# A change to a kernel

A Trainium2 kernel in raw Bass. Each change is traced through the code before it is run; then its result is given, and at the end why.

## The inputs

From the reference program:

~~~python
D_MODEL = 2048
BATCH = 1
SEQ = 256
DEPTH = 2
N_EVEN = (DEPTH + 1) // 2
N_ODD = DEPTH // 2
RMS_EPS = 1e-6
HG_HEADS = 8
HG_KDIM = 128
HG_VDIM = D_MODEL // 2 // HG_HEADS
HG_CHUNK = 64
HG_K_TOTAL = HG_HEADS * HG_KDIM
HG_V_TOTAL = HG_HEADS * HG_VDIM
SB_HEADS = 8
SB_HEAD_DIM = D_MODEL // 2 // SB_HEADS
SB_BLOCK = 128
SB_TOTAL = SB_HEADS * SB_HEAD_DIM
AB_SIZES = (HG_K_TOTAL, HG_K_TOTAL, HG_V_TOTAL, HG_V_TOTAL, SB_TOTAL, SB_TOTAL, SB_TOTAL)
AB_IN_DIM = sum(AB_SIZES)
AB_SPLITS = tuple(int(v) for v in np.cumsum(AB_SIZES)[:-1])
MIX_WIDTH = HG_V_TOTAL + SB_TOTAL
POOL_WINDOWS = (2, 4, 8, 16)
N_POOL_GROUPS = len(POOL_WINDOWS)
POOL_GROUP = D_MODEL // N_POOL_GROUPS
FFN_HIDDEN = -(-8 * D_MODEL // (3 * 256)) * 256
kernel_name = 'hgrn2_stickbreak_pool_hybrid'
_drawn_inputs = setup_inputs
def setup_inputs(seed: int = 0) -> dict:
    key = jax.random.key(seed)
    ks = jax.random.split(key, 14)
    f32 = jnp.float32
    nrm = lambda k, shape, fan_in: jax.random.normal(k, shape, f32) * (fan_in ** -0.5)
    return {
        'x': jax.random.normal(ks[0], (BATCH, SEQ, D_MODEL), f32),
        'mix_norm': 1.0 + 0.02 * jax.random.normal(ks[1], (DEPTH, D_MODEL), f32),
        'ffn_norm': 1.0 + 0.02 * jax.random.normal(ks[2], (DEPTH, D_MODEL), f32),
        'final_norm': 1.0 + 0.02 * jax.random.normal(ks[3], (D_MODEL,), f32),
        'ab_w_in': nrm(ks[4], (N_EVEN, D_MODEL, AB_IN_DIM), D_MODEL),
        'lb_logits': 0.1 * jax.random.normal(ks[5], (N_EVEN + 1, HG_K_TOTAL), f32),
        'hg_out_norm': 1.0 + 0.02 * jax.random.normal(ks[6], (N_EVEN, HG_VDIM), f32),
        'ab_w_out': nrm(ks[7], (N_EVEN, MIX_WIDTH, D_MODEL), MIX_WIDTH),
        'pool_w': nrm(ks[8], (N_ODD, N_POOL_GROUPS, POOL_GROUP, POOL_GROUP), POOL_GROUP),
        'pool_scale': 1.0 + 0.02 * jax.random.normal(ks[9], (N_ODD, D_MODEL), f32),
        'ffn_w_gate': nrm(ks[10], (DEPTH, D_MODEL, FFN_HIDDEN), D_MODEL),
        'ffn_w_up': nrm(ks[11], (DEPTH, D_MODEL, FFN_HIDDEN), D_MODEL),
        'ffn_w_down': nrm(ks[12], (DEPTH, FFN_HIDDEN, D_MODEL), FFN_HIDDEN),
    }
def setup_inputs(seed=0):
    import zlib
    import numpy as np
    out = dict(_drawn_inputs(seed))
    spreads = {}
    factors = {'mix_norm': 2.741,
     'ffn_norm': 3.272,
     'final_norm': 2.939,
     'lb_logits': 8.0,
     'hg_out_norm': 6.301,
     'pool_scale': 4.78}
    for name, (base, spread) in spreads.items():
        noise = np.random.default_rng([zlib.crc32(name.encode()), seed]).standard_normal(out[name].shape)
        drawn = base * np.exp(spread * noise) if base else spread * noise
        out[name] = __import__('jax').numpy.asarray(drawn.astype(out[name].dtype))
    for name, factor in factors.items():
        out[name] = (out[name] * factor).astype(out[name].dtype)
    return out
~~~

## The kernel

This version passes the check below. Parts that the changes do not touch are left out, as marked.

~~~python
from contextlib import ExitStack, contextmanager
import concourse.bass as bass
from concourse import mybir
F32 = mybir.dt.float32
F32R = mybir.dt.float32r
U32 = mybir.dt.uint32
ALU = mybir.AluOpType
ACT = mybir.ActivationFunctionType
AX = mybir.AxisListType
P = 128
TOKENS = 256
D = 2048
DT = D // P
FFN = 5632
HEADS = 8
PAIRS = HEADS // 2
EPS = 1e-6
RING = 4
COLS = 256
DEPTH = 8
SLOT = DEPTH * COLS
QA, FA, IA, GA, QB, KB, VB = (1024 * n for n in range(7))
UNITS = (4, 4, 3)
WIDE = 512
WINDOWS = (2, 4, 8, 16)
GROUPS = len(WINDOWS)
SPILL = 16
HG_LINKS = 30
LEVELS = 7
S_V, J_V = (0, 12), (0, 5)
S_QK, J_QK = (4, 8, 16, 20), (1, 3, 6, 8)
HG_SLOTS, HG_JOBS = 8, 4
S_HG, J_HG = 24, 10
X_HG = 2 * PAIRS
S_OUTB, J_OUTB = S_HG + HG_SLOTS * PAIRS, J_HG + HG_JOBS * PAIRS
S_OUTA, J_OUTA = S_OUTB + 8, J_OUTB + 4
UNIT_ALL = sum(UNITS)
FFN_SLOTS = 8 * UNIT_ALL + 4 * UNIT_ALL
FFN_JOBS = 2 * UNIT_ALL + 4 * len(UNITS)
S_FFN0, J_FFN0 = S_OUTA + 8, J_OUTA + 4
S_POOL, J_POOL = S_FFN0 + FFN_SLOTS, J_FFN0 + FFN_JOBS
S_FFN1, J_FFN1 = S_POOL + GROUPS, J_POOL + GROUPS
SLOTS, JOBS = S_FFN1 + FFN_SLOTS, J_FFN1 + FFN_JOBS
T_OUT, T_H0 = 0, 4
T_POOL = T_H0 + UNIT_ALL
T_MIX = T_POOL + 4
T_H1 = T_MIX + 4
T_HIDDEN = (T_H0, T_H1)
N_MIX0, N_FFN0, N_MIX1, N_FFN1, N_FINAL = range(5)
V_MIX, V_FFN, V_LB, V_HGN, V_ALL = 0, 32, 64, 80, 81
def ffn_groups(s0, j0):
    out, u = [], 0
    for n in UNITS:
        out.append((s0, j0, u, n))
        s0, j0, u = s0 + 12 * n, j0 + 2 * n + 4, u + n
    return out
class Count:
    def __init__(self, base, stride=0, i=0):
        self.base, self.stride, self.i = base, stride, i
    def __add__(self, k):
        return Count(self.base + k, self.stride, self.i)
    def times(self, k):
        return Count(self.base * k, self.stride * k, self.i)
    def lap(self):
        return Count(self.base // RING, self.stride // RING, self.i)
    @property
    def place(self):
        assert self.stride % RING == 0
        return self.base % RING
    @property
    def parity(self):
        assert self.stride % 2 == 0
        return self.base % 2
    @property
    def value(self):
        return self.base + self.i * self.stride if self.stride else self.base
def need(eng, semaphore, count):
    v = count.value if isinstance(count, Count) else count
    if not (isinstance(v, int) and v <= 0):
        eng.wait_ge(semaphore, v)
class Chain:
    def __init__(self, eng, sem):
        self.eng, self.sem, self.base, self.n, self.used = eng, sem, 0, 0, 0
    def link(self, ins):
        ins.then_inc(self.sem, 1)
        self.n += 1
    def settle(self):
        self.eng.wait_ge(self.sem, self.base + self.n)
    @contextmanager
    def loop(self, first, end, per):
        start = self.base + self.n
        with self.eng.Fori(first, end) as i:
            self.base, self.n = i * per + (start - first * per), 0
            yield i
            assert self.n == per, f"{self.n} links in a loop's body"
        self.base, self.n = start + (end - first) * per, 0
def one(tile):
    v = tile.value if isinstance(tile, Count) else tile
    return slice(v, v + 1) if isinstance(v, int) else bass.ds(v, 1)
def both(tile):
    v = tile.value
    return slice(v, v + 2) if isinstance(v, int) else bass.ds(v, 2)
def tiles_of(p):
    return both(p.times(2))
def trunk(nc, x, mix_norm, ffn_norm, final_norm, ab_w_in, lb_logits, hg_out_norm, ab_w_out,
          pool_w, pool_scale, w_gate, w_up, w_down, out):
    with ExitStack() as ctx:
        def sb(name, shape, dt=F32):
            return ctx.enter_context(nc.sbuf_tensor(name, shape, dt))
        def sem(name):
            return ctx.enter_context(nc.semaphore(name))
        def semaphores(name, n):
            return [sem(f"{name}{i}") for i in range(n)]
# ... lines 114 to 119 left out
        ident = sb("ident", [P, P])
        ones = sb("ones", [P, P])
        vecs = sb("vecs", [P, V_ALL])
        vrows = sb("vrows", [P, P])
# ... lines 124 to 135 left out
        def pair(a):
            return work[:, a:a + 512].rearrange("p (c t) -> p c t", c=2)
# ... lines 138 to 160 left out
        main = ctx.enter_context(nc.psum_tensor("main", [P, 4, 512], F32))
        aux = ctx.enter_context(nc.psum_tensor("aux", [P, 4, 512], F32))
        def start_bank(n):
            return (main if n < 4 else aux)[:, n % 4, :].rearrange("p (c t) -> p c t", c=2)
        def bank(job):
            return main[:, 2 * job.parity:2 * job.parity + 2, :]
# ... lines 167 to 174 left out
        vec_T = sem("vec_T")
        vecs_ready = sem("vecs_ready")
        lb_diff = sem("lb_diff")
        lb_ready = sem("lb_ready")
        h_hi = sem("h_hi")
# ... lines 180 to 191 left out
        row_rstd = sem("row_rstd")
# ... lines 193 to 196 left out
        h_ready = sem("h_ready")
# ... lines 198 to 210 left out
        w_T = sem("w_T")
        sb_pv = sem("sb_pv")
        z_done = sem("z_done")
        level_done = sem("level_done")
        diag_done = sem("diag_done")
        hg_pv = sem("hg_pv")
        hg_mean = sem("hg_mean")
        out_stored = sem("out_stored")
        dve_chain = sem("dve_chain")
        vec_loaded = sem("vec_loaded")
        pool_chain = sem("pool_chain")
        turned = sem("turned")
        turn_hi = sem("turn_hi")
        turn_taken = sem("turn_taken")
        sq_done = sem("sq_done")
        row_sum = sem("row_sum")
        gate_sig = sem("gate_sig")
        hid_made = sem("hid_made")
        x_mixed = sem("x_mixed")
# ... lines 230 to 237 left out
        def _(sp):
            x_rows = x[0].rearrange("(h p) d -> p h d", p=P)
            def load_x(c):
                sp.dma_start(xn[:, :, WIDE * c:WIDE * (c + 1)], x_rows[:, :, WIDE * c:WIDE * (c + 1)]
                             ).then_inc(x_loaded[c], 16)
            def load(s, src, depth):
                need(sp, lo_ready, s + (1 - RING))
                size = depth * src.shape[-1]
                dst = raw[:, s.place, 0:size].rearrange("p (k c) -> p k c", k=depth)
                sp.dma_start(dst, src).then_inc(raw_loaded[s.place], 16)
            def block_rows(w, row, depth, col):
                return w[row:row + depth * P, bass.ds(col, COLS)].rearrange("(k p) c -> p k c", p=P)
            def wide_rows(w, row, col, depth=4):
                return w[row:row + depth * P, col:col + WIDE].rearrange("(k p) c -> p k c", p=P)
            def first_half(a):
                return raw[:, 0, 1024 * a:1024 * (a + 1)].rearrange("p (k c) -> p k c", k=2)
            load_x(0)
            sp.dma_start(first_half(0), wide_rows(ab_w_in[0], 0, VB, 2)).then_inc(raw_first, 16)
            load_x(1)
            sp.dma_start(first_half(1), wide_rows(ab_w_in[0], 2 * P, VB, 2)).then_inc(raw_loaded[0], 16)
            load(Count(1), wide_rows(ab_w_in[0], WIDE, VB), 4)
            for k in (2, 3):
                load_x(k)
                load(Count(k), wide_rows(ab_w_in[0], WIDE * k, VB), 4)
            for v in range(2):
                if v == 1:
                    for k in range(4):
                        load(Count(S_V[v] + k), wide_rows(ab_w_in[0], WIDE * k, VB + WIDE * v), 4)
                for p in (2 * v, 2 * v + 1):
                    for n, part in enumerate((QB, KB)):
                        for half in range(2):
                            load(Count(S_QK[p] + 2 * n + half),
                                 block_rows(ab_w_in[0], 1024 * half, DEPTH, part + COLS * p), DEPTH)
            with sp.Fori(1, PAIRS + 1) as p:
                for n, part in enumerate((FA, QA, IA, GA)):
                    for half in range(2):
                        load(Count(S_HG + 2 * n + half - HG_SLOTS, HG_SLOTS, p),
                             block_rows(ab_w_in[0], 1024 * half, DEPTH, p * COLS + (part - COLS)), DEPTH)
            for s0, row in ((S_OUTB, 1024), (S_OUTA, 0)):
                for m in range(4):
                    for i in range(2):
                        load(Count(s0 + 2 * m + i), wide_rows(ab_w_out[0], row + WIDE * i, WIDE * m), 4)
            sp.wait_ge(hg_out, PAIRS)
            sp.dma_start(across, pool_scale[0].partition_broadcast(P)).then_inc(scale_loaded, 16)
            for layer, s_ffn in enumerate((S_FFN0, S_FFN1)):
                if layer == 1:
                    for g in range(GROUPS):
                        load(Count(S_POOL + g), pool_w[0, g].rearrange("(k p) c -> p k c", p=P), 4)
                for s0, j0, u0, n in ffn_groups(s_ffn, 0):
# ... lines 287 to 295 left out
                    if layer == 1 and u0 == 0:
                        sp.wait_ge(job_emptied, J_POOL + GROUPS)
                        sp.dma_start(across, final_norm.partition_broadcast(P)).then_inc(final_loaded, 16)
            for h in range(2):
                for n, (a, b) in enumerate(((0, 3 * WIDE), (3 * WIDE, D))):
                    sp.wait_ge(out_scaled[2 * h + n], 1)
                    sp.dma_start(out[0, h * P:(h + 1) * P, a:b], xn[:, h, a:b]).then_inc(out_stored, 16)
            sp.wait_ge(out_stored, 4 * 16)
        @block.gpsimd
        def _(pool):
# ... lines 306 to 356 left out
            for g in range(GROUPS):
                for at, width in tiles:
                    m = window[:, g, at:at + P]
                    nc.gpsimd.tensor_tensor(m, m, ident[:], ALU.subtract).then_inc(windows_made, 1)
        @block.scalar
        def _(sc):
            def copy(out_, in_):
                return nc.scalar.copy(out_, in_)
            def split(s):
                need(sc, raw_loaded[s.place], (s.lap() + 1).times(16))
                need(sc, slot_used, s + (1 - RING))
                copy(hi[:, s.place, :], raw[:, s.place, :]).then_inc(hi_ready, 1)
            def take_cross(s, job):
                need(sc, slot_used, s + 1)
                need(sc, job_emptied, job)
                copy(cross[:], bank(job)[:, :, TOKENS:]).then_inc(cross_ready, 1)
            def sigmoid(out_, in_, scale=1.0):
                return nc.scalar.activation(out_, in_, ACT.Sigmoid, scale=scale)
            def root(out_, in_, scale):
                return nc.scalar.activation(out_, in_, ACT.Sqrt, bias=eps[:, 0:1], scale=scale)
            for src, at, n in ((mix_norm.rearrange("l (t p) -> (l t) p", p=P), V_MIX, 32),
                               (ffn_norm.rearrange("l (t p) -> (l t) p", p=P), V_FFN, 32),
                               (lb_logits.rearrange("l (t p) -> (l t) p", p=P), V_LB, 16),
                               (hg_out_norm, V_HGN, 1)):
                sc.dma_start(vrows[at:at + n, :], src).then_inc(vec_loaded, 16)
            sc.wait_ge(vec_T, 1)
            copy(vecs[:], aux[:, 3, 0:V_ALL]).then_inc(vecs_ready, 1)
            sc.wait_ge(vecs_ready, 1)
            def h_hi_of(c):
                sc.wait_ge(x_T, c + 1)
                for d in range(4):
                    ins = nc.scalar.mul(act[:, 4 * c + d, 0, :], start_bank(2 * c + d // 2)[:, d % 2, :],
                                        vecs[:, V_MIX + 4 * c + d:V_MIX + 4 * c + d + 1])
                ins.then_inc(h_hi, 1)
            h_hi_of(0)
            sc.wait_ge(raw_first, 16)
            copy(hi[:, 0, 0:1024], raw[:, 0, 0:1024]).then_inc(hi_first, 1)
            h_hi_of(1)
            sc.wait_ge(raw_loaded[0], 16)
            copy(hi[:, 0, 1024:], raw[:, 0, 1024:]).then_inc(hi_ready, 1)
            split(Count(1))
            h_hi_of(2)
            split(Count(2))
            h_hi_of(3)
            split(Count(3))
            for h in range(2):
                if h == 0:
                    for c in range(4):
                        sc.wait_ge(x_loaded[c], 16)
                else:
                    sc.wait_ge(row_sq, 1)
                nc.scalar.activation(junk, xn[:, h, :], ACT.Square, accum_out=rows[:, h:h + 1]).then_inc(row_sq, 1)
            sc.wait_ge(ident_made, 1)
            sc.wait_ge(row_sq, 2)
            root(rows, rows, 1.0 / D).then_inc(row_rms, 1)
            sc.wait_ge(lb_diff, 1)
            sigmoid(lbs[:, 0, :], lbs[:, 1, :]).then_inc(lb_ready, 1)
            def sb_after(s):
                for p in range(PAIRS):
                    done = S_QK[p] + 4
                    if s == done:
                        if p == 0:
                            sc.wait_ge(pads_made, 1)
                            sc.wait_ge(z_scale_made, 2)
                        sc.wait_ge(z_done, p + 1)
                        sigmoid(sg2[:, :, 0:P], aux[:, 1:3, 0:P], z_scale[:, 0, 0:1])
                        sigmoid(sg2[:, :, P + 1:W2 - 1], aux[:, 1:3, P:3 * P], z_scale[:, 0, 1:2])
                        sigmoid(kp2[:, :, 0:P], aux[:, 1:3, 0:P], z_scale[:, 1, 0:1])
                        sigmoid(kp2[:, :, P + 1:W2 - 1], aux[:, 1:3, P:3 * P], z_scale[:, 1, 1:2]).then_inc(sb_sig, 1)
                    if s == done + 2:
                        sc.wait_ge(w_T, p + 1)
                        copy(att_sb, aux[:, 1:3, 0:3 * P]).then_inc(wt_ready, 1)
                    if s == done + 3:
                        sc.wait_ge(sb_pv, p + 1)
                        copy(mid[:, 8 + 2 * p:10 + 2 * p, 0, :], aux[:, 3, :].rearrange("p (h t) -> p h t", h=2)
                             ).then_inc(sb_hi, 1)
            for v in range(2):
                for c in range(4):
                    split(Count(S_V[v] + c + RING))
                    sb_after(S_V[v] + c)
                for p in (2 * v, 2 * v + 1):
                    for j in range(4):
                        s = S_QK[p] + j
                        if j % 2:
                            take_cross(Count(s), Count(J_QK[p] + j // 2))
                        split(Count(s + RING))
                        sb_after(s)
            def hg_own(p, j):
# ... lines 445 to 457 left out
            def hg_last(p, j):
                if j == 0:
                    need(sc, level_done, p.times(LEVELS + 1) + (LEVELS + 1))
                    copy(att_cross, aux[:, 2, 0:2 * P].rearrange("p (h t) -> p h t", h=2)).then_inc(cross_att, 1)
                if j == 1:
                    need(sc, hg_pv, p + 1)
# ... lines 464 to 468 left out
                if j == 3:
                    need(sc, hg_o, p + 1)
                    copy(mid[:, tiles_of(p), 0, :], xl[0]).then_inc(hg_hi, 1)
            for j in range(HG_SLOTS):
                hg_own(Count(0), j)
# ... lines 474 to 478 left out
            def take_hi(k, dst, gain):
                sc.wait_ge(turned, k + 1)
                if gain is None:
                    copy(dst, aux[:, 2:4, :].rearrange("p b (d t) -> p (b d) t", t=TOKENS)).then_inc(turn_hi, 1)
                    return
                for d in range(4):
                    ins = nc.scalar.mul(dst[:, d, :], aux[:, 2 + d // 2, (d % 2) * TOKENS:(d % 2 + 1) * TOKENS],
                                        vecs[:, gain + d:gain + d + 1])
                ins.then_inc(turn_hi, 1)
            def take_hidden(layer, u, u_local):
                take_hi(T_HIDDEN[layer] + u, mid[:, 4 * u_local:4 * u_local + 4, 0, :], None)
            def take_x(k, m, gain):
                take_hi(k, act[:, 4 * m:4 * m + 4, 0, :], gain + 4 * m)
            def square(norm, m):
                for h in range(2):
                    need(sc, sq_done, 8 * (norm - 1) + 2 * m + h)
                    nc.scalar.activation(squares, xn[:, h, WIDE * m:WIDE * (m + 1)], ACT.Square,
                                         accum_out=ssq[:, h, m:m + 1]).then_inc(sq_done, 1)
            def row_root(norm):
                sc.wait_ge(row_sum, norm)
                root(norms[:, norm, :], norms[:, norm, :], 1.0 / D).then_inc(row_rms, 1)
# ... lines 500 to 509 left out
            def gate_root(s, job, u):
                sc.wait_ge(slot_used, s + 1)
                for h in range(2):
                    norm = N_FFN0 if job < J_FFN1 else N_FFN1
                    sigmoid(sig[:, h, :], bank(Count(job))[:, h, :], norms[:, norm, h:h + 1]).then_inc(gate_sig, 1)
            for layer, (s_ffn, j_ffn) in enumerate(((S_FFN0, J_FFN0), (S_FFN1, J_FFN1))):
# ... lines 516 to 526 left out
                for g, (s0, j0, u0, n) in enumerate(ffn_groups(s_ffn, j_ffn)):
                    for i in range(n):
                        first = u0 + i == 0
                        for b in range(8):
                            s = s0 + 8 * i + b
                            if b == 3:
                                if first:
                                    sc.wait_ge(row_rstd, 2 * layer + 2)
                                gate_root(s, j0 + 2 * i, u0 + i)
                            split(Count(s + RING))
# ... lines 537 to 561 left out
            row_root(N_FINAL)
            sc.wait_ge(row_rstd, N_FINAL + 1)
            sc.wait_ge(x_gained, 3)
            nc.scalar.mul(xn[:, 1, 0:3 * WIDE], xn[:, 1, 0:3 * WIDE],
                          norms[:, N_FINAL, 1:2]).then_inc(out_scaled[2], 1)
        @block.vector
        def _(ve):
            V = nc.vector
            chain = Chain(ve, dve_chain)
            def mul(out_, a, b):
                return V.tensor_tensor(out_, a, b, ALU.mult)
            def split(s):
                need(ve, hi_ready, s + 1)
                V.tensor_tensor(lo[:, s.place, :], raw[:, s.place, :], hi[:, s.place, :].bitcast(F32),
                                ALU.subtract).then_inc(lo_ready, 1)
            def empty(out_, s, job, crosses):
                need(ve, cross_ready, crosses + 1)
                V.tensor_tensor(out_, bank(job)[:, :, 0:TOKENS], cross[:], ALU.add).then_inc(job_emptied, 1)
            def divide(a, job):
                need(ve, job_emptied, job + 1)
                mul(a, a, rstd2).then_inc(divided, 1)
            def add_residual(s, job, m):
                need(ve, slot_used, s + 1)
                xs = xn[:, :, WIDE * m:WIDE * (m + 1)]
                V.tensor_tensor(xs, xs, bank(job), ALU.add).then_inc(job_emptied, 1)
            def h_lo(c):
                ve.wait_ge(h_hi, c + 1)
                for d in range(4):
                    ins = V.scalar_tensor_tensor(act[:, 4 * c + d, 1, :], start_bank(2 * c + d // 2)[:, d % 2, :],
                                                 vecs[:, V_MIX + 4 * c + d:V_MIX + 4 * c + d + 1],
                                                 act[:, 4 * c + d, 0, :].bitcast(F32), ALU.mult, ALU.subtract)
                    if d < 3:
                        chain.link(ins)
                ins.then_inc(h_ready, 1)
            h_lo(0)
            ve.wait_ge(hi_first, 1)
            V.tensor_tensor(lo[:, 0, 0:1024], raw[:, 0, 0:1024], hi[:, 0, 0:1024].bitcast(F32),
                            ALU.subtract).then_inc(lo_first, 1)
            h_lo(1)
            ve.wait_ge(hi_ready, 1)
            V.tensor_tensor(lo[:, 0, 1024:], raw[:, 0, 1024:], hi[:, 0, 1024:].bitcast(F32),
                            ALU.subtract).then_inc(lo_ready, 1)
            split(Count(1))
            h_lo(2)
            split(Count(2))
            h_lo(3)
            split(Count(3))
            V.tensor_tensor(lbs[:, 1, :], vecs[:, V_LB:V_LB + HEADS], vecs[:, V_LB + HEADS:V_LB + 2 * HEADS],
                            ALU.subtract).then_inc(lb_diff, 1)
            ve.wait_ge(row_rms, 1)
            V.reciprocal(rows, rows).then_inc(row_rstd, 1)
            ve.wait_ge(row_rstd, 1)
            for h in range(2):
                V.tensor_scalar(diag[:, h, :], ident[:], rows[:, h:h + 1], None, ALU.mult).then_inc(diag_ready, 1)
            for n, sign in enumerate((1.0, -1.0)):
                V.tensor_scalar(z_scale[:, n, :], rows, sign * float(P) ** -0.5, None, ALU.mult
                                ).then_inc(z_scale_made, 1)
            def sb_after(s):
                for p in range(PAIRS):
                    done = S_QK[p] + 4
                    if s == done:
                        ve.wait_ge(sb_sig, p + 1)
                        for at in (0, P + 1 + P):
                            a, b = kp2[:, :, at:at + P], sg2[:, :, at:at + P]
                            chain.link(V.tensor_tensor(a, a, tri[:, 1:2, :].to_broadcast((P, 2, P)), ALU.max))
                            chain.link(V.tensor_tensor(b, b, tri[:, 0:1, :].to_broadcast((P, 2, P)), ALU.mult))
                        chain.settle()
                        chain.link(V.tensor_tensor_scan(cum[:, ::-1], kp[:, ::-1], reset[:, ::-1], 0.0,
                                                        ALU.mult, ALU.add))
                        chain.settle()
                        mul(sg[:, 0:2 * W2 - 1], sg[:, 0:2 * W2 - 1], cum[:, 1:2 * W2]).then_inc(w_ready, 1)
                    if s == done + 3:
                        ve.wait_ge(sb_hi, p + 1)
                        V.tensor_tensor(mid[:, 8 + 2 * p:10 + 2 * p, 1, :],
                                        aux[:, 3, :].rearrange("p (h t) -> p h t", h=2),
                                        mid[:, 8 + 2 * p:10 + 2 * p, 0, :].bitcast(F32), ALU.subtract).then_inc(sb_out, 1)
            def keep_values(dst, s, job, width):
                need(ve, slot_used, s + 1)
                for n in range(2):
                    ins = V.tensor_scalar(dst[:, :, n, :],
                                          bank(job)[:, n, 0:width].rearrange("p (h v) -> p h v", v=P),
                                          rows[:, n:n + 1], None, ALU.mult)
                    if n == 0:
                        chain.link(ins)
                ins.then_inc(job_emptied, 1)
            for v in range(2):
                for c in range(4):
                    s = S_V[v] + c
                    if c == 3:
                        ve.wait_ge(row_rstd, 1)
                        need(ve, sb_pv, 2 * v)
                        keep_values(values, Count(s), Count(J_V[v]), WIDE)
                    split(Count(s + RING))
                    sb_after(s)
                for p in (2 * v, 2 * v + 1):
                    for j in range(4):
                        s = S_QK[p] + j
                        job, crosses = Count(J_QK[p] + j // 2), Count(2 * p + j // 2)
                        if j == 1:
                            need(ve, z_done, p)
                            empty(q, Count(s), job, crosses)
                        if j == 3:
                            if p == 0:
                                ve.wait_ge(rstd_bc, 1)
                                chain.link(V.tensor_copy(rstd[:], aux[:, 3, 0:TOKENS]))
                                ve.wait_ge(lb_ready, 1)
                                chain.link(V.tensor_scalar(lbs[:, 1, :], lbs[:, 0, :], -1.0, 1.0, ALU.mult, ALU.add))
                                chain.settle()
                            empty(k, Count(s), job, crosses)
# ... lines 671 to 673 left out
            def halves(a, lv):
                return a.rearrange("p h (n two j) -> p (h n) two j", two=2, j=1 << lv)
            def level(p, lv):
                h, n = 1 << lv, TOKENS >> lv
                X, Q, K, A, B = (halves(a, lv) for a in (xl[lv % 2], q, k, pre, suf))
                need(ve, level_done, p.times(LEVELS + 1) + (lv - 1))
                chain.link(mul(X[:, :, 0, :], K[:, :, 0, :], B[:, :, 0, :]))
                if lv > 0:
                    chain.settle()
                mul(X[:, :, 1, :], Q[:, :, 1, :], A[:, :, 1, :]).then_inc(x_level, 1)
                if lv > 1:
                    keep_level(lv - 2)
# ... lines 686 to 690 left out
            def keep_level(lv):
                h = 1 << lv
                o = att_own.rearrange("p g (n two j) -> p g n two j", two=2, j=h)[:, :, :, 1, :]
                m = lmask[:, lv:lv + 1, :].rearrange("p a (n j) -> p a n j", j=h).to_broadcast((P, 4, 64 // h, h))
                d = aux[:, 1 + lv % 2, 0:4 * 64].rearrange("p (g n j) -> p g n j", g=4, j=h)
                V.copy_predicated(o, m.bitcast(U32), d).then_inc(level_kept, 1)
            def hg_own(p, j):
                s, job = p.times(HG_SLOTS) + (S_HG + j), p.times(HG_JOBS) + (J_HG + j // 2)
                if j == 1:
# ... lines 700 to 710 left out
                    chain.settle()
                    V.tensor_scalar(k, pre, -1.0, 1.0, ALU.mult, ALU.add).then_inc(f_ready, 1)
                elif j == 3:
                    empty(xl[1], s, job, p.times(3) + (X_HG + 1))
# ... lines 715 to 719 left out
                    need(ve, q_sig, p + 1)
                    mul(q, q, xl[1]).then_inc(q_ready, 1)
                    need(ve, q_ready, p + 1)
                elif j == 5:
# ... lines 724 to 734 left out
                elif j == 7:
# ... lines 736 to 740 left out
                    need(ve, g_sig, p + 1)
                    mul(gate, gate, vT).then_inc(g_ready, 1)
                elif j == 4:
                    need(ve, f_ready, p + 1)
# ... lines 745 to 755 left out
            def hg_last(p, j):
# ... lines 757 to 771 left out
                if j == 3:
                    need(ve, hg_hi, p + 1)
                    V.tensor_tensor(mid[:, tiles_of(p), 1, :], xl[0], mid[:, tiles_of(p), 0, :].bitcast(F32),
                                    ALU.subtract).then_inc(hg_out, 1)
            for j in range(HG_SLOTS):
                hg_own(Count(0), j)
# ... lines 778 to 785 left out
            def take_lo(k, dst, gain):
                ve.wait_ge(turn_hi, k + 1)
                if gain is None:
                    V.tensor_tensor(dst[:, :, 1, :], aux[:, 2:4, :].rearrange("p b (d t) -> p (b d) t", t=TOKENS),
                                    dst[:, :, 0, :].bitcast(F32), ALU.subtract).then_inc(turn_taken, 1)
                    return
                for d in range(4):
# ... lines 793 to 799 left out
            def take_hidden(layer, u, u_local):
                take_lo(T_HIDDEN[layer] + u, mid[:, 4 * u_local:4 * u_local + 4, :, :], None)
            def take_x(k, m, gain):
                take_lo(k, act[:, 4 * m:4 * m + 4, :, :], gain + 4 * m)
            def sum_rows(norm):
                ve.wait_ge(sq_done, 8 * norm)
                V.tensor_reduce(norms[:, norm, :], ssq[:], AX.X, ALU.add).then_inc(row_sum, 1)
            def invert(norm):
                ve.wait_ge(row_rms, norm + 1)
                V.reciprocal(norms[:, norm, :], norms[:, norm, :]).then_inc(row_rstd, 1)
            def gate_out(job, u, norm):
                for h in range(2):
                    ve.wait_ge(gate_sig, 2 * u + h + 1)
                    ins = V.scalar_tensor_tensor(hid[:, h, :], bank(job)[:, h, :], norms[:, norm, h:h + 1],
                                                 sig[:, h, :], ALU.mult, ALU.mult)
                    if h == 0:
                        chain.link(ins)
                ins.then_inc(job_emptied, 1)
            def up_out(s, job, norm):
                need(ve, slot_used, s + 1)
                need(ve, job_emptied, job)
                chain.settle()
                for h in range(2):
                    ins = V.scalar_tensor_tensor(hid[:, h, :], bank(job)[:, h, :], norms[:, norm, h:h + 1],
                                                 hid[:, h, :], ALU.mult, ALU.mult)
                    if h == 0:
                        chain.link(ins)
                ins.then_inc(job_emptied, 1)
            def keep_z(g):
                s, job = Count(S_POOL + g), Count(J_POOL + g)
                need(ve, slot_used, s + 1)
                need(ve, mix_done, g - 1)
                for h in range(2):
                    ins = V.scalar_tensor_tensor(zt[g % 2][:, h, :], bank(job)[:, h, :],
                                                 norms[:, N_MIX1, h:h + 1], across[:, WIDE * g:WIDE * (g + 1)],
                                                 ALU.mult, ALU.mult)
                    if h == 0:
                        chain.link(ins)
                ins.then_inc(job_emptied, 1)
            def mix_in(g):
                ve.wait_ge(mix_done, g + 1)
                xs = xn[:, :, WIDE * g:WIDE * (g + 1)]
                V.tensor_tensor(xs, xs, aux[:, 0:2, :], ALU.add).then_inc(x_mixed, 1)
# ... lines 843 to 857 left out
            for layer, (s_ffn, j_ffn) in enumerate(((S_FFN0, J_FFN0), (S_FFN1, J_FFN1))):
                norm = (N_FFN0, N_FFN1)[layer]
                if layer == 1:
                    ve.wait_ge(scale_loaded, 16)
                    for g in range(GROUPS):
# ... lines 863 to 868 left out
                        else:
                            sum_rows(N_MIX1)
                            invert(N_MIX1)
                            ve.wait_ge(row_rstd, N_MIX1 + 1)
                            keep_z(g)
                            split(Count(S_POOL + g + RING))
                            take_x(T_POOL + 3, 3, V_MIX + DT)
                for g, (s0, j0, u0, n) in enumerate(ffn_groups(s_ffn, j_ffn)):
                    for i in range(n):
                        first = u0 + i == 0
                        for b in range(8):
                            s = s0 + 8 * i + b
                            if b == 3:
                                if first:
                                    invert(norm)
                                    ve.wait_ge(row_rstd, norm + 1)
                                gate_out(Count(j0 + 2 * i), UNIT_ALL * layer + u0 + i, norm)
                            if b == 7:
# ... lines 887 to 921 left out
            invert(N_FINAL)
            ve.wait_ge(row_rstd, N_FINAL + 1)
            ve.wait_ge(x_gained, 3)
            chain.settle()
            V.tensor_scalar(xn[:, 0, 0:3 * WIDE], xn[:, 0, 0:3 * WIDE], norms[:, N_FINAL, 0:1], None,
                            ALU.mult).then_inc(out_scaled[0], 1)
            ve.wait_ge(job_emptied, JOBS)
            for h in range(2):
                xs = xn[:, h, 3 * WIDE:]
                V.scalar_tensor_tensor(xs, xs, norms[:, N_FINAL, h:h + 1], across[:, 3 * WIDE:],
                                       ALU.mult, ALU.mult).then_inc(out_scaled[2 * h + 1], 1)
        @block.tensor
        def _(pe):
            mm = nc.tensor.matmul
            def slot(s, job, rhs, k0, depth, first, last):
                if first:
                    need(pe, job_emptied, job + (-1))
                need(pe, lo_ready, s + 1)
                for c in range(2):
                    for n in range(depth):
                        at = n * COLS + c * P
                        mm(bank(job)[:, c, :], hi[:, s.place, at:at + P], rhs[:, k0 + n, :, :],
                           start=(first and n == 0), stop=False)
                        ins = mm(bank(job)[:, c, TOKENS:], lo[:, s.place, at:at + P], rhs[:, k0 + n, 0, :],
                                 start=False, stop=(last and n == depth - 1))
                ins.then_inc(slot_used, 1)
            def turn(out_, in_):
                return nc.tensor.transpose(out_, in_, ident[:])
            def turn_x(c):
                pe.wait_ge(x_loaded[c], 16)
                for d in range(4):
                    for h in range(2):
                        ins = turn(start_bank(2 * c + d // 2)[:, d % 2, h * P:(h + 1) * P],
                                   xn[:, h, (4 * c + d) * P:(4 * c + d + 1) * P])
                ins.then_inc(x_T, 1)
            def weigh(o, v0, v1, a00, a01, a11):
                mm(o[:, 0:P], v0, a00, start=True, stop=False)
                mm(o[:, P:2 * P], v0, a01, start=False, stop=False)
                return mm(o[:, P:2 * P], v1, a11, start=False, stop=True)
            def sb_after(s):
                for p in range(PAIRS):
                    done = S_QK[p] + 4
                    if s == done:
                        pe.wait_ge(divided, p + 1)
                        for h in range(2):
                            mm(aux[:, 1 + h, 0:P], q[:, h, 0:P], k[:, h, 0:P], start=True, stop=True)
                            ins = mm(aux[:, 1 + h, P:3 * P], q[:, h, P:], k[:, h, :], start=True, stop=True)
                        ins.then_inc(z_done, 1)
                    if s == done + 2:
                        pe.wait_ge(w_ready, p + 1)
                        for h in range(2):
                            for n, at in enumerate((0, P + 1, 2 * P + 1)):
                                ins = turn(aux[:, 1 + h, n * P:(n + 1) * P], sg2[:, h, at:at + P])
                        ins.then_inc(w_T, 1)
                    if s == done + 3:
                        pe.wait_ge(wt_ready, p + 1)
                        pe.wait_ge(job_emptied, J_V[p // 2] + 1)
                        need(pe, sb_out, p)
                        for h in range(2):
                            v0, v1 = (values[:, 2 * (p % 2) + h, n, :] for n in range(2))
                            ins = weigh(aux[:, 3, h * TOKENS:(h + 1) * TOKENS], v0, v1,
                                        *(att[:, h, n, :] for n in range(3)))
                        ins.then_inc(sb_pv, 1)
            def wide(s, job, lhs, k0, first, last):
                if first:
                    need(pe, job_emptied, job - 1)
                pe.wait_ge(hi_ready, s + 1)
                at = s % RING
                for c in range(2):
                    for h in range(2):
                        o = bank(Count(job))[:, h, :]
                        for n in range(4):
                            w_hi = hi[:, at, n * WIDE:(n + 1) * WIDE]
                            mm(o, lhs[:, k0 + n, c, h * P:(h + 1) * P], w_hi,
                               start=(first and c == 0 and n == 0), stop=False)
                pe.wait_ge(lo_ready, s + 1)
                for h in range(2):
                    o = bank(Count(job))[:, h, :]
                    for n in range(4):
                        w_lo = lo[:, at, n * WIDE:(n + 1) * WIDE]
                        ins = mm(o, lhs[:, k0 + n, 0, h * P:(h + 1) * P], w_lo, start=False,
                                 stop=(last and n == 3))
                ins.then_inc(slot_used, 1)
            def wide_tiles(s, job, lhs, k0, tiles):
                at = s % RING
                for n in tiles:
                    w_hi, w_lo = (a[:, at, n * WIDE:(n + 1) * WIDE] for a in (hi, lo))
                    for h in range(2):
                        o = bank(Count(job))[:, h, :]
                        t_hi, t_lo = (lhs[:, k0 + n, c, h * P:(h + 1) * P] for c in range(2))
                        mm(o, t_hi, w_hi, start=(n == 0), stop=False)
                        mm(o, t_hi, w_lo, start=False, stop=False)
                        ins = mm(o, t_lo, w_hi, start=False, stop=False)
                return ins
            def natural(s, job, k0, first, last):
# ... lines 1017 to 1019 left out
                for n in range(DEPTH):
                    w_hi, w_lo = (a[:, s.place, n * COLS:(n + 1) * COLS] for a in (hi, lo))
                    for h in range(2):
                        o = bank(job)[:, h, 0:COLS]
                        t_hi, t_lo = (act[:, k0 + n, c, h * P:(h + 1) * P] for c in range(2))
                        mm(o, t_hi, w_hi, start=(first and n == 0), stop=False)
                        mm(o, t_hi, w_lo, start=False, stop=False)
                        ins = mm(o, t_lo, w_hi, start=False, stop=(last and n == DEPTH - 1))
                ins.then_inc(slot_used, 1)
            pe.wait_ge(ident_made, 1)
            turn_x(0)
            pe.wait_ge(vec_loaded, 4 * 16)
            nc.tensor.transpose(aux[:, 3, 0:V_ALL], vrows[0:V_ALL, :], ident[0:V_ALL, 0:V_ALL]).then_inc(vec_T, 1)
            turn_x(1)
            for v in range(2):
                for c in range(4):
                    s = S_V[v] + c
                    if s == 0:
                        pe.wait_ge(h_ready, 1)
                        pe.wait_ge(lo_first, 1)
                        wide_tiles(0, 0, act, 0, (0, 1))
                        pe.wait_ge(lo_ready, 1)
                        wide_tiles(0, 0, act, 0, (2, 3)).then_inc(slot_used, 1)
                    else:
                        if v == 0:
                            pe.wait_ge(h_ready, c + 1)
                        wide(s, J_V[v], act, 4 * c, c == 0, c == 3)
                    if s == 0:
                        turn_x(2)
                    if s == 1:
                        pe.wait_ge(vecs_ready, 1)
                        turn_x(3)
                    sb_after(s)
                for p in (2 * v, 2 * v + 1):
                    for j in range(4):
                        slot(Count(S_QK[p] + j), Count(J_QK[p] + j // 2), act, DEPTH * (j % 2), DEPTH,
                             j % 2 == 0, j % 2 == 1)
                        if p == 0 and j == 0:
                            pe.wait_ge(diag_ready, 2)
                            mm(aux[:, 3, 0:TOKENS], ones[:], diag.rearrange("p h t -> p (h t)"), start=True, stop=True
                               ).then_inc(rstd_bc, 1)
                        sb_after(S_QK[p] + j)
            def level(p, lv):
# ... lines 1063 to 1066 left out
                X = xl[lv % 2]
# ... lines 1068 to 1125 left out
            pe.wait_ge(sb_out, PAIRS)
            def turn_wide(k, src):
                need(pe, turn_taken, k)
                for d in range(4):
                    for h in range(2):
                        at = (d % 2) * TOKENS + h * P
                        ins = turn(aux[:, 2 + d // 2, at:at + P], src[:, h, d * P:(d + 1) * P])
                ins.then_inc(turned, 1)
            def turn_hidden(layer, u, job):
                pe.wait_ge(job_emptied, job + 1)
                turn_wide(T_HIDDEN[layer] + u, hid)
            def turn_xn(k, m):
                turn_wide(k, xn[:, :, WIDE * m:WIDE * (m + 1)])
            def mix(g):
                if g == 0:
                    pe.wait_ge(windows_made, 2 * GROUPS)
                pe.wait_ge(job_emptied, J_POOL + g + 1)
                need(pe, x_mixed, g)
                Z = zt[g % 2]
                mm(aux[:, 0, :], window[:, g, 0:P], Z[:, 0, :], start=True, stop=True)
                mm(aux[:, 1, :], window[:, g, 2 * P:], Z[:, 1, :], start=True, stop=False)
                mm(aux[:, 1, :], window[:, g, P:2 * P], Z[:, 0, :], start=False, stop=True).then_inc(mix_done, 1)
# ... lines 1148 to 1199 left out
_INS = ["x", "mix_norm", "ffn_norm", "final_norm", "ab_w_in", "lb_logits", "hg_out_norm", "ab_w_out",
        "pool_w", "pool_scale", "ffn_w_gate", "ffn_w_up", "ffn_w_down"]
def kernel(**inputs):
# ... lines 1203 to 1207 left out
    for name in _INS:
        a = np.ascontiguousarray(inputs[name])
        arrays[f"in_{name}"] = a
        args.append(nc.dram_tensor(f"in_{name}", a.shape, mybir.dt.from_np(a.dtype), kind="ExternalInput").ap())
    args.append(nc.dram_tensor("out_0", (1, TOKENS, D), F32, kind="ExternalOutput").ap())
# ... lines 1213 to 1215 left out
~~~

## The check

Each version is built for the chip and then run in the instruction-level simulator with its race detector on. The run must end, and the outputs must be finite and agree with the reference within bounds. A version can fail by a data race, a semaphore race, a deadlock, NaN or inf, wrong values, a read of memory that it has not written, or a refusal by the build. The simulator fills memory that was never written with NaN and refuses most reads of bytes that still belong to an earlier tile.

## Change 1, to the kernel above

~~~diff
--- before.py
+++ after.py
@@ -217,6 +217,7 @@
         hg_mean = sem("hg_mean")
         out_stored = sem("out_stored")
         dve_chain = sem("dve_chain")
+        mix_loaded = sem("mix_loaded")
         vec_loaded = sem("vec_loaded")
         pool_chain = sem("pool_chain")
         turned = sem("turned")
@@ -251,6 +252,8 @@
                 return w[row:row + depth * P, col:col + WIDE].rearrange("(k p) c -> p k c", p=P)
             def first_half(a):
                 return raw[:, 0, 1024 * a:1024 * (a + 1)].rearrange("p (k c) -> p k c", k=2)
+            sp.dma_start(vrows[V_MIX:V_MIX + 32, :], mix_norm.rearrange("l (t p) -> (l t) p", p=P)
+                         ).then_inc(mix_loaded, 16)
             load_x(0)
             sp.dma_start(first_half(0), wide_rows(ab_w_in[0], 0, VB, 2)).then_inc(raw_first, 16)
             load_x(1)
@@ -374,20 +377,18 @@
                 return nc.scalar.activation(out_, in_, ACT.Sigmoid, scale=scale)
             def root(out_, in_, scale):
                 return nc.scalar.activation(out_, in_, ACT.Sqrt, bias=eps[:, 0:1], scale=scale)
-            for src, at, n in ((mix_norm.rearrange("l (t p) -> (l t) p", p=P), V_MIX, 32),
-                               (ffn_norm.rearrange("l (t p) -> (l t) p", p=P), V_FFN, 32),
+            for src, at, n in ((ffn_norm.rearrange("l (t p) -> (l t) p", p=P), V_FFN, 32),
                                (lb_logits.rearrange("l (t p) -> (l t) p", p=P), V_LB, 16),
                                (hg_out_norm, V_HGN, 1)):
                 sc.dma_start(vrows[at:at + n, :], src).then_inc(vec_loaded, 16)
             sc.wait_ge(vec_T, 1)
-            copy(vecs[:], aux[:, 3, 0:V_ALL]).then_inc(vecs_ready, 1)
+            copy(vecs[:, 0:V_FFN], aux[:, 2, 0:V_FFN]).then_inc(vecs_ready, 1)
             sc.wait_ge(vecs_ready, 1)
             def h_hi_of(c):
                 sc.wait_ge(x_T, c + 1)
                 for d in range(4):
-                    ins = nc.scalar.mul(act[:, 4 * c + d, 0, :], start_bank(2 * c + d // 2)[:, d % 2, :],
-                                        vecs[:, V_MIX + 4 * c + d:V_MIX + 4 * c + d + 1])
-                ins.then_inc(h_hi, 1)
+                    nc.scalar.mul(act[:, 4 * c + d, 0, :], start_bank(2 * c + d // 2)[:, d % 2, :],
+                                  vecs[:, V_MIX + 4 * c + d:V_MIX + 4 * c + d + 1]).then_inc(h_hi, 1)
             h_hi_of(0)
             sc.wait_ge(raw_first, 16)
             copy(hi[:, 0, 0:1024], raw[:, 0, 0:1024]).then_inc(hi_first, 1)
@@ -395,10 +396,13 @@
             sc.wait_ge(raw_loaded[0], 16)
             copy(hi[:, 0, 1024:], raw[:, 0, 1024:]).then_inc(hi_ready, 1)
             split(Count(1))
+            sc.wait_ge(vec_T, 2)
+            copy(vecs[:, V_FFN:], aux[:, 3, V_FFN:V_ALL]).then_inc(vecs_ready, 1)
             h_hi_of(2)
             split(Count(2))
             h_hi_of(3)
             split(Count(3))
+            split(Count(4))
             for h in range(2):
                 if h == 0:
                     for c in range(4):
@@ -406,6 +410,7 @@
                 else:
                     sc.wait_ge(row_sq, 1)
                 nc.scalar.activation(junk, xn[:, h, :], ACT.Square, accum_out=rows[:, h:h + 1]).then_inc(row_sq, 1)
+                split(Count(5 + h))
             sc.wait_ge(ident_made, 1)
             sc.wait_ge(row_sq, 2)
             root(rows, rows, 1.0 / D).then_inc(row_rms, 1)
@@ -432,7 +437,8 @@
                              ).then_inc(sb_hi, 1)
             for v in range(2):
                 for c in range(4):
-                    split(Count(S_V[v] + c + RING))
+                    if v == 1 or c == 3:
+                        split(Count(S_V[v] + c + RING))
                     sb_after(S_V[v] + c)
                 for p in (2 * v, 2 * v + 1):
                     for j in range(4):
@@ -585,14 +591,12 @@
                 xs = xn[:, :, WIDE * m:WIDE * (m + 1)]
                 V.tensor_tensor(xs, xs, bank(job), ALU.add).then_inc(job_emptied, 1)
             def h_lo(c):
-                ve.wait_ge(h_hi, c + 1)
                 for d in range(4):
-                    ins = V.scalar_tensor_tensor(act[:, 4 * c + d, 1, :], start_bank(2 * c + d // 2)[:, d % 2, :],
-                                                 vecs[:, V_MIX + 4 * c + d:V_MIX + 4 * c + d + 1],
-                                                 act[:, 4 * c + d, 0, :].bitcast(F32), ALU.mult, ALU.subtract)
-                    if d < 3:
-                        chain.link(ins)
-                ins.then_inc(h_ready, 1)
+                    ve.wait_ge(h_hi, 4 * c + d + 1)
+                    V.scalar_tensor_tensor(act[:, 4 * c + d, 1, :], start_bank(2 * c + d // 2)[:, d % 2, :],
+                                           vecs[:, V_MIX + 4 * c + d:V_MIX + 4 * c + d + 1],
+                                           act[:, 4 * c + d, 0, :].bitcast(F32), ALU.mult, ALU.subtract
+                                           ).then_inc(h_ready, 1)
             h_lo(0)
             ve.wait_ge(hi_first, 1)
             V.tensor_tensor(lo[:, 0, 0:1024], raw[:, 0, 0:1024], hi[:, 0, 0:1024].bitcast(F32),
@@ -606,6 +610,9 @@
             split(Count(2))
             h_lo(3)
             split(Count(3))
+            split(Count(4))
+            split(Count(5))
+            ve.wait_ge(vecs_ready, 2)
             V.tensor_tensor(lbs[:, 1, :], vecs[:, V_LB:V_LB + HEADS], vecs[:, V_LB + HEADS:V_LB + 2 * HEADS],
                             ALU.subtract).then_inc(lb_diff, 1)
             ve.wait_ge(row_rms, 1)
@@ -647,11 +654,13 @@
             for v in range(2):
                 for c in range(4):
                     s = S_V[v] + c
+                    if v == 1 or c == 2:
+                        split(Count(s + RING))
                     if c == 3:
-                        ve.wait_ge(row_rstd, 1)
                         need(ve, sb_pv, 2 * v)
                         keep_values(values, Count(s), Count(J_V[v]), WIDE)
-                    split(Count(s + RING))
+                        if v == 0:
+                            split(Count(s + RING))
                     sb_after(s)
                 for p in (2 * v, 2 * v + 1):
                     for j in range(4):
@@ -1027,27 +1036,30 @@
                         ins = mm(o, t_lo, w_hi, start=False, stop=(last and n == DEPTH - 1))
                 ins.then_inc(slot_used, 1)
             pe.wait_ge(ident_made, 1)
+            pe.wait_ge(mix_loaded, 16)
+            nc.tensor.transpose(aux[:, 2, 0:V_FFN], vrows[0:V_FFN, :], ident[0:V_FFN, 0:V_FFN]).then_inc(vec_T, 1)
             turn_x(0)
-            pe.wait_ge(vec_loaded, 4 * 16)
+            turn_x(1)
+            pe.wait_ge(vec_loaded, 3 * 16)
             nc.tensor.transpose(aux[:, 3, 0:V_ALL], vrows[0:V_ALL, :], ident[0:V_ALL, 0:V_ALL]).then_inc(vec_T, 1)
-            turn_x(1)
             for v in range(2):
                 for c in range(4):
                     s = S_V[v] + c
                     if s == 0:
-                        pe.wait_ge(h_ready, 1)
                         pe.wait_ge(lo_first, 1)
+                        pe.wait_ge(h_ready, 2)
                         wide_tiles(0, 0, act, 0, (0, 1))
+                        pe.wait_ge(vecs_ready, 1)
+                        turn_x(2)
+                        pe.wait_ge(h_ready, 4)
                         pe.wait_ge(lo_ready, 1)
                         wide_tiles(0, 0, act, 0, (2, 3)).then_inc(slot_used, 1)
                     else:
                         if v == 0:
-                            pe.wait_ge(h_ready, c + 1)
+                            pe.wait_ge(h_ready, 4 * (c + 1))
                         wide(s, J_V[v], act, 4 * c, c == 0, c == 3)
                     if s == 0:
-                        turn_x(2)
-                    if s == 1:
-                        pe.wait_ge(vecs_ready, 1)
+                        pe.wait_ge(vecs_ready, 2)
                         turn_x(3)
                     sb_after(s)
                 for p in (2 * v, 2 * v + 1):
~~~

### Trace

1. The hunks, in order.
- New semaphore `mix_loaded`.
- SP: the `mix_norm` DMA into `vrows[0:32]` moves to the head of the queue and adds 16 to `mix_loaded`.
- ACT: three loads remain on `vec_loaded`. The first copy takes `aux[:, 2, 0:32]` into `vecs[:, 0:32]`. `h_hi` rises once per `mul`.
- ACT: a second copy takes `aux[:, 3, 32:81]` into `vecs[:, 32:]` behind `vec_T >= 2`. `split(4)` moves up.
- ACT: `split(5)` and `split(6)` follow the two Squares.
- ACT loop: the split runs only for `v == 1 or c == 3`.
- DVE `h_lo`: one wait on `h_hi` and one increment of `h_ready` per `d`; chain links removed.
- DVE: `split(4)` and `split(5)` move up; `vecs_ready >= 2` precedes the `lbs` subtract.
- DVE loop: splits rearranged; `wait_ge(row_rstd, 1)` removed.
- PE: two vector transposes (`aux` banks 2 and 3); `turn_x(2)` and `turn_x(3)` move up; `h_ready` thresholds rescaled.

2. Bank map. `start_bank(n)` is `main[:, n]` for n < 4 and `aux[:, n - 4]` above. `turn_x(c)` writes `start_bank(2c + d//2)`: c=0 main 0,1; c=1 main 2,3; c=2 aux 0,1; c=3 aux 2,3. Each bank holds two `d` values, at columns 0:256 and 256:512. `bank(job 0)` is `main[:, 0:2]`, and `[:, h, :]` is one whole 512-column bank.

3. Vector loads and transposes. The first transpose reads `vrows[0:32]` after `mix_loaded >= 16`; only that DMA raises it. Shapes: input 32 partitions by 128, identity 32 by 32, output 128 by 32 fp32 in PSUM. The second reads `vrows[0:81]` after `vec_loaded >= 48`, the full sum of three DMAs, and after the earlier `mix_loaded` wait on the same queue. Every row read has been written.

4. `vec_T` and `vecs_ready`. Can the value 1 be met by the second increment? Both `vec_T` increments sit on PE transposes, and the Trainium skill, "PSUM — Partial Sum Buffer", states that matmuls start and complete in program order. The second `vecs_ready` increment is issued after `sc.wait_ge(vecs_ready, 1)`. So 1 means the first copy and 2 means both. `turn_x(3)` overwrites aux 2 and 3 behind `pe.wait_ge(vecs_ready, 2)`, which covers both copies out of those banks. The DVE read of `vecs[:, 64:80]` has `vecs_ready >= 2`; later reads of `V_FFN` and `V_HGN` come after it. This part closes.

5. The new `h_hi`/`h_lo` handshake, c=0. ACT issues four `mul`s with no wait between them: d=0 reads main 0 columns 0:256 (h_hi=1), d=1 reads main 0 columns 256:512 (h_hi=2), d=2 and d=3 read main 1 (3, 4). DVE d=0 waits for `h_hi >= 1` and reads main 0 columns 0:256, all 128 partitions. Is that read ordered against ACT's d=1 read of main 0? It needs only h_hi=1, and ACT d=1 waits for nothing from DVE. The two engines can read the same bank and quadrants at once. The Trainium skill, "PSUM — Partial Sum Buffer", says that a ScalarE read with a VectorE read on one bank and quadrant raises the collision error, even at disjoint columns. The old single wait covered all four `mul`s. DVE d=2 (h_hi >= 3) against ACT d=3 repeats this on main 1, and every c repeats it. This is an unordered pair of reads; the Trainium skill does not say whether the simulator reports read against read.

6. The PE start. The old code waited for all of `h_lo(0)` before any `wide_tiles`. The new code has `pe.wait_ge(h_ready, 2)` and then `wide_tiles(0, 0, act, 0, (0, 1))`. Its SBUF inputs are `act` tiles 0 and 1, hi and lo: DVE d=0 and d=1 give h_ready=2, so the inputs are ready. Its outputs: n=0, h=0 writes main 0 with `start=True`; n=0, h=1 writes `bank(Count(0))[:, 1, :]`, which is main 1, columns 0:512, also with `start=True`.

7. Who still reads main 1 at h_ready=2? `turn_x(0)` put the transposed x tiles d=2 and d=3 there. ACT d=2, d=3 and DVE d=2, d=3 read them, and DVE's reads complete at h_ready=3 and 4. Do PE's other waits cover them? On PE before that matmul: `ident_made`, `mix_loaded`, `x_loaded`, `vec_loaded`, `lo_first >= 1`, `h_ready >= 2`. The `h_ready >= 4` wait comes only after `turn_x(2)`. The remaining candidate is `lo_first`.

8. `lo_first`. DVE increments it with the subtract issued after `h_lo(0)`, behind `ve.wait_ge(hi_first, 1)`; `hi_first` sits on the ACT copy issued after `h_hi_of(0)`. So when `lo_first` reaches 1, a DVE instruction later than d=3 has completed. DVE d=3 itself waited for `h_hi >= 4`, and that wait blocks the queue ahead of the subtract, so ACT's four reads are ordered by semaphore before `lo_first`. For DVE's own reads the same skill page calls the VectorE queue strict FIFO: completion of the later subtract follows d=2 and d=3 in that queue. This narrows step 7: on an in-order engine main 1 has been read before PE overwrites it. The order rests on queue order rather than on a wait for h_ready=4, so a residual risk stays.

9. `turn_x(2)` writes aux 0,1, unused until then. `h_hi_of(2)` waits for `x_T >= 3`, `h_hi_of(3)` for 4. `wide(s)` waits for `h_ready >= 8, 12, 16` at c=1,2,3, matching 4(c+1). Job 0 stays in main 0,1 while `h_lo(1)` reads main 2,3. Job 1 writes main 2,3 after h_ready=16.

10. Deadlock. ACT's second copy follows `split(1)` and needs `vec_T >= 2`, which PE gives before any wait on ACT compute; its `vec_loaded` wait is met by DMAs that ACT issues ahead of its first wait. PE's `vecs_ready >= 2` therefore resolves. ACT `split(4)` needs `slot_used >= 1` and a load needing `lo_ready >= 1`; `split(5)` needs 2 and `split(6)` needs 3, that is `wide(2)`, which needs h_ready=12 and `lo_ready >= 3`, both issued on DVE before `split(4)`. DVE `split(5)` needs `hi_ready >= 6`, given before `root`; `lb_diff` follows and ACT waits for it afterwards. No cycle forms.

11. Split sequence. ACT: 1 to 6, then 7 at c=3, then 8 onward. DVE: 1 to 5, 6 at c=2, 7 at c=3 after `keep_values`; for v=1, 16 to 19, with 19 before `keep_values`. DVE `split(19)` needs `hi_ready >= 20`; ACT's needs `slot_used >= 16`, from `wide(15)`, which needs no DVE work after that point. Each slot is split once, in order.

12. The removed `row_rstd` wait duplicates `ve.wait_ge(row_rstd, 1)` after the reciprocal. `chain` counts its links as traced, so its waits stay consistent. Lines of `level`, `natural`, `hg_own`, `hg_last` and `take_lo` are partly left out and are not judged.

13. Weighing. The fault met first is step 5: ACT d=1 and DVE d=0 on main bank 0, with no order, printed in full and present for every c. Second ranks the PE overwrite of main 1, closed only through `lo_first` and queue order. No deadlock or unwritten read was found. The forecast is a PSUM bank conflict reported as a data race.

Verdict before the run: it fails with a data race (chance of passing: 25 in 100).

### Result

The version failed with a data race.

~~~text
PsumBankConflict: PSUM bank conflict (core 0): DVE READ(main) and the earlier Activation READ(main) both use PSUM bank 0, partitions 0-31, and nothing orders them: the earlier instruction is Activation instruction #6 and engine DVE is only synchronized with Activation instructions through #5.
Prior Instruction I-861 : ACT Activation out=[dt.float32r@act_set+512:[[8192, 128], [1, 256]]] in=[dt.float32@main_set+256:[[2048, 128], [1, 256]], 0, dt.float32@vecs_set+1:[[81, 128], [1, 1]], 0] func=ActivationFunctionType.Identity  update:S[h_hi]++1
Current Instruction I-2293 : DVE TensorScalarPtr wait:S[h_hi]>=1 out=[dt.float32r@act_set+256:[[8192, 128], [1, 256]]] in=[dt.float32@main_set:[[2048, 128], [1, 256]], dt.float32@vecs_set:[[81, 128], [1, 1]], dt.float32@act_set:[[8192, 128], [1, 256]]] op0=AluOpType.mult reverse0=False op1=AluOpType.subtract reverse1=False apply_transpose=False is_tensor_scalar_addr=False is_scalar_tensor_tensor=True is_tensor_tensor_scan=False negate_second_output=False  update:S[h_ready]++1
~~~

## Trying a fix

Step 5 found this. Activation instruction #6 is the `mul` with d=1, reading `main_set+256`; the DVE read of `main_set` is d=0, released by `h_hi>=1`, which covers Activation only through #5. This repair holds each DVE read until both `mul`s of its bank are done.

~~~diff
--- before.py
+++ after.py
@@ -593,5 +593,5 @@
             def h_lo(c):
                 for d in range(4):
-                    ve.wait_ge(h_hi, 4 * c + d + 1)
+                    ve.wait_ge(h_hi, 4 * c + 2 * (d // 2) + 2)
                     V.scalar_tensor_tensor(act[:, 4 * c + d, 1, :], start_bank(2 * c + d // 2)[:, d % 2, :],
                                            vecs[:, V_MIX + 4 * c + d:V_MIX + 4 * c + d + 1],
~~~

DVE d=0 and d=1 now wait for count 4c+2, d=2 and d=3 for 4c+4, so both ACT reads of a bank precede both DVE reads. Later `mul`s use other banks. The total stays 16 and no ACT `mul` waits for DVE, so no cycle arises. PE still overwrites main 1 behind `lo_first`, which follows all of `h_lo(0)` in the DVE queue. The left-out aliases, such as `junk`, leave some risk from the moved splits. Chance of passing: 84 in 100.

The patched version passed the check.

The pass confirms the order the wait supplies: DVE enters a bank only after both ScalarE reads of it. The patched version was not run on a chip. It cures the fault, giving up DVE d against ACT d+1 within a bank; `h_ready >= 2` stays. The forecast's "no ACT `mul` waits for DVE" holds only directly: from c=2 `x_T` comes behind PE's waits on `lo_first` and `h_ready`. There is still no cycle.

## Why change 1 failed

The rule comes from the Trainium skill, "PSUM — Partial Sum Buffer": two engines on one bank and quadrant at once collide, a ScalarE read with a VectorE read included. Before the change `h_hi` rose once for each `c`, on the last `mul`, and `ve.wait_ge(h_hi, c + 1)` covered all four reads. By that page overlapping reads on a chip would bring status 1004 and wrong data for the readers (not run).

The trace in hindsight. Step 5 decided it. The doubt of step 5 is settled: the simulator reports read against read. The repeats at d=2/d=3 and at later c were not reported; the repair covers them.

The second suspect, PE writing main 1 behind `h_ready >= 2` and `lo_first`, stands unchanged in the patched version, so the simulator accepts that order. Step 8 rested on VectorE queue order for DVE's own reads. Step 10's finding of no deadlock and step 12's `chain` counts rest on the printed lines; the pass bears them out in the simulator.

To carry over. When one cross-engine wait over several PSUM reads is split into per-instruction waits, map each instruction to its bank and check that the second engine's threshold covers every access of the first engine to that bank in the same quadrants, reads at other columns included, unless that access is itself held until the second engine's access is done.
